# A change to a kernel

A Trainium2 kernel in Tile for eight cores. Each change is traced through the code before it is run; then its result is given, and at the end why.

## The inputs

From the reference program:

~~~python
D_MODEL = 1024
BATCH = 1
SEQ = 1024
DEPTH = 1
CHUNK = 64
MEM_LEN = 256
Q_BLOCK = 128
FOX_HEADS = 8
FOX_HEAD_DIM = 64
FOX_WIDTH = FOX_HEADS * FOX_HEAD_DIM
FORGET_BIAS = 2.0
SSM_GROUP = 16
SSM_WIDTH = 512
SSM_GROUPS = SSM_WIDTH // SSM_GROUP
SSM_STATE = 64
DT_MIN = 1e-3
DT_MAX = 1e-1
CA_HEADS = 8
CA_HEAD_DIM = 64
CA_WIDTH = CA_HEADS * CA_HEAD_DIM
CA_LEFT_CHUNKS = 8
CA_BAND = (CA_LEFT_CHUNKS + 1) * CHUNK
REL_MIN = -(CHUNK - 1)
REL_MAX = 4 * CHUNK
N_REL = REL_MAX - REL_MIN + 1
N_BRANCH = 3
XA_HEADS = 4
XA_HEAD_DIM = D_MODEL // XA_HEADS
D_FF = 2816
CONV_WIDTH = 3
DN_ALPHA = (2 * DEPTH) ** 0.25
DN_BETA = (8 * DEPTH) ** -0.25
LN_EPS = 1e-5
NEG_INF = -1e30
_SPLITS = (FOX_WIDTH, FOX_WIDTH, FOX_WIDTH, FOX_HEADS, SSM_WIDTH,
           CA_WIDTH, CA_WIDTH, CA_WIDTH, D_MODEL, D_MODEL, D_MODEL)
N_IN = sum(_SPLITS)
kernel_name = "hybrid_fox_s5_chunkattn_deepnorm"
~~~

The reference program's inputs, by name, type and shape, before any split over the cores:

~~~text
x: bfloat16 [1, 1024, 1024]
mem: bfloat16 [1, 256, 1024]
w_in: bfloat16 [1, 1024, 6664]
b_in: bfloat16 [1, 6664]
ssm_lambda_re: bfloat16 [1, 32, 64]
ssm_lambda_im: bfloat16 [1, 32, 64]
ssm_log_dt: bfloat16 [1, 32]
ssm_b_re: bfloat16 [1, 32, 64, 16]
ssm_b_im: bfloat16 [1, 32, 64, 16]
ssm_c_re: bfloat16 [1, 32, 16, 64]
ssm_c_im: bfloat16 [1, 32, 16, 64]
ssm_d: bfloat16 [1, 512]
ca_rel_bias: bfloat16 [1, 8, 320]
w_fox_o: bfloat16 [1, 512, 1024]
w_ssm_glu: bfloat16 [1, 512, 2048]
w_ca_o: bfloat16 [1, 512, 1024]
w_o: bfloat16 [1, 1024, 1024]
xa_wq: bfloat16 [1, 1024, 1024]
xa_wkv: bfloat16 [1, 1024, 2048]
xa_wo: bfloat16 [1, 1024, 1024]
ffn_w_up: bfloat16 [1, 1024, 5632]
ffn_conv_w: bfloat16 [1, 3, 2816]
ffn_conv_b: bfloat16 [1, 2816]
ffn_w_down: bfloat16 [1, 2816, 1024]
ln_g: bfloat16 [1, 3, 1024]
ln_b: bfloat16 [1, 3, 1024]
~~~

## The kernel

This version passes the check below. Parts that the changes do not touch are left out, as marked.

~~~python
import math
from contextlib import ExitStack
import ml_dtypes
import numpy as np
import concourse.bass as bass
from concourse import mybir
from concourse.replica_groups import get_cc_xor_peer_info
AF = mybir.ActivationFunctionType
OP = mybir.AluOpType
AX = mybir.AxisListType
BF = mybir.dt.bfloat16
F32 = mybir.dt.float32
GROUPS = [list(range(8))]
ALPHA = 2.0 ** 0.25
EPS = 1e-5
NEG = -1e30
BIG = 3.0e38
MAGIC = 12582912.0
TWO_PI = 2.0 * math.pi
PI_F = 3.1415925
C_FQ, C_FK, C_FV, C_FF, C_SU, C_CQ, C_CK, C_CV, C_G = 0, 512, 1024, 1536, 1544, 2056, 2568, 3080, 3592
def input_shard_spec():
    all8 = ("core_a", "core_b", "hbm")
    quad = ("core_a", "core_b")
    return {
        "mem": (None, "hbm", None),
        "xa_wq": (None, None, quad),
        "xa_wo": (None, quad, None),
        "ssm_lambda_re": (None, all8, None),
        "ssm_lambda_im": (None, all8, None),
        "ssm_log_dt": (None, all8),
        "ssm_b_re": (None, all8, None, None),
        "ssm_b_im": (None, all8, None, None),
        "ssm_c_re": (None, all8, None, None),
        "ssm_c_im": (None, all8, None, None),
        "ssm_d": (None, all8),
        "ca_rel_bias": (None, all8, None),
    }
def _consts():
    eye = np.eye(128, dtype=np.float32)
    i = np.arange(128)
    cm = np.where(i[:, None] >= i[None, :], 0.0, NEG).astype(np.float32)
    return np.concatenate([eye, cm, eye[::-1]], axis=1).astype(ml_dtypes.bfloat16)
def _fconsts():
    f = np.zeros((128, 260), np.float32)
    f[:, 0:257] = np.arange(257)[None, :]
    f[:64, 258] = 1.0
    f[64:, 258] = -1.0
    return f.astype(ml_dtypes.bfloat16)
def kernel(tc, ins, outs):
    nc = tc.nc
    out = outs[0]
    V, S, G, PE, SY = nc.vector, nc.scalar, nc.gpsimd, nc.tensor, nc.sync
    es = ExitStack()
    with es, nc.allow_non_contiguous_dma(reason="small per-core slices"), nc.allow_low_precision(
        reason="bf16 activations"
    ):
        def table(name):
            tc.keep_in_program_order(S.preload_act_table_set(name))
        pers = es.enter_context(tc.sbuf_pool(name="pers", bufs=1))
        w1 = es.enter_context(tc.sbuf_pool(name="w1", bufs=3))
        wa = es.enter_context(tc.sbuf_pool(name="wa", bufs=1))
        w16 = wa.tile([128, 8192], BF, tag="w", name="w16")
        used = [0]
        def carve(n):
            used[0] += n
            assert used[0] <= 8192
            return w16[:, used[0] - n : used[0]]
        ctab = nc.inline_tensor(_consts(), name="ctab")
        ftab = nc.inline_tensor(_fconsts(), name="ftab")
        cst = pers.tile([128, 384], BF, name="cst")
        SY.dma_start(out=cst[:, 0:128], in_=ctab[:, 0:128])
        ident, cmask, flip = (cst[:, 128 * k : 128 * (k + 1)] for k in range(3))
        w_in = ins["w_in"][0].rearrange("(k p) n -> p k n", p=128)
        b_in = ins["b_in"]
        oT_r = pers.tile([128, 8, 128], BF, name="oT_r")
        gy_r = pers.tile([128, 8, 64], BF, name="gy_r")
        gate_r = pers.tile([128, 8, 384], BF, name="gate_r")
        xa_r = pers.tile([128, 8, 2048], BF, name="xa_r")
        x_own = pers.tile([128, 1024], BF, name="x_own")
        tbT = pers.tile([128, 1024], BF, name="tbT")
        vecs = pers.tile([128, 128], F32, name="vecs")
        epst = pers.tile([128, 1], F32, name="epst")
        V.memset(epst[:], EPS / (ALPHA * ALPHA))
        wup = ins["ffn_w_up"][0].rearrange("(k p) n -> p k n", p=128)
        wdn = ins["ffn_w_down"][0].rearrange("(m p) n -> p m n", p=128)
        chunks = {}
        def load(name, pool, dep=None):
            t = pool.tile([128, 8192], BF, tag="w", name=name)
            if dep is not None:
                V.tensor_copy(out=t[:, 0:1], in_=dep)
            if name in ("g1", "a0"):
                V.tensor_copy(out=t[:, 0:1], in_=oT_r[:, 0, 0:1])
            kind, i = name[0], int(name[1:])
            if kind in "ga":
                n = min(1024, 2816 - 1024 * i)
                c0 = 1024 * i + (2816 if kind == "g" else 0)
                tv = t[:, 0 : 8 * n].rearrange("p (k n) -> p k n", k=8)
                SY.dma_start(out=tv, in_=wup[:, :, c0 : c0 + n])
            else:
                n = min(8, 22 - 8 * i)
                tv = t[:, 0 : 1024 * n].rearrange("p (m n) -> p m n", m=n)
                SY.dma_start(out=tv, in_=wdn[:, 8 * i : 8 * i + n, :])
            chunks[name] = tv
        with tc.sbuf_pool(name="A", bufs=1) as A, tc.psum_pool(name="PA", bufs=1) as PA:
            def ps_s(nm):
                return PA.tile([128, 1024], F32, tag="s", bufs=2, name=nm)
            def ps_mm(nm):
                return PA.tile([128, 512], F32, tag="mm", bufs=2, name=nm)
            def ps_mmb(nm):
                return PA.tile([128, 1024], BF, tag="mm", bufs=2, name=nm)
            def t4(shape, dt, nm):
                return A.tile(shape, dt, tag="t4", bufs=4, name=nm)
            def b2(shape, nm):
                return A.tile(shape, BF, tag="b2", bufs=6, name=nm)
            xT = A.tile([128, 8, 1024], BF, name="xT")
            wqk = carve(2048).rearrange("p (k a c) -> p k a c", k=8, a=2)
            wv = carve(1040).rearrange("p (k c) -> p k c", k=8)
            wsu = carve(512).rearrange("p (k c) -> p k c", k=8)
            wg = A.tile([128, 8, 384], BF, name="wg")
            rb = A.tile([1, 320], BF, name="rb")
            G.dma_start(out=rb[:], in_=ins["ca_rel_bias"][0])
            lamrow = A.tile([8, 128], BF, name="lamrow")
            for q, nm in enumerate(("ssm_lambda_re", "ssm_lambda_im")):
                G.dma_start(
                    out=lamrow[4 * q : 4 * q + 4, :].rearrange("g (h p) -> g h p", h=2),
                    in_=ins[nm][0].unsqueeze(1).to_broadcast([4, 2, 64]),
                )
            ldt = A.tile([128, 4], BF, name="ldt")
            G.dma_start(out=ldt[:], in_=ins["ssm_log_dt"][0].partition_broadcast(128))
            ft = A.tile([128, 260], BF, name="ft")
            G.dma_start(out=ft[:], in_=ftab[:, :])
            er = b2([1, 768], "er")
            er_d = nc.dram_tensor("er_d", [1, 768], BF)
            V.tensor_copy(out=er[:, 384:703], in_=rb[:, 318::-1])
            V.tensor_copy(out=er[:, 0:384], in_=rb[:, 319:320].to_broadcast([1, 384]))
            V.tensor_copy(out=er[:, 703:768], in_=rb[:, 0:1].to_broadcast([1, 65]))
            G.dma_start(out=er_d[:, :], in_=er[:])
            nidx = ft[:, 0:257]
            sgn = A.tile([128, 1], F32, name="sgn")
            V.tensor_copy(out=sgn[:], in_=ft[:, 258:259])
            def x_t(j):
                SY.dma_start_transpose(out=xT[:, j, :], in_=ins["x"][0, :, 128 * j : 128 * j + 128])
            for j in range(8):
                x_t(j)
            pids, pidg = S.partition_id(), G.partition_id()
            pid = SY.partition_id()
            pidv = V.partition_id()
            def load_qk(a, E, p):
                for c0, c in ((0, (C_FQ, C_FK)[a]), (64, (C_CQ, C_CK)[a])):
                    E.dma_start(out=wqk[:, :, a, c0 : c0 + 64], in_=w_in[:, :, bass.ds(c + p * 64, 64)])
            load_qk(1, S, pids)
            load_qk(0, SY, pid)
            SY.dma_start(out=cst[:, 128:384], in_=ctab[:, 128:384])
            SY.dma_start(out=wsu, in_=w_in[:, :, bass.ds(C_SU + pid * 64, 64)])
            S.dma_start(out=wv[:, :, 0:64], in_=w_in[:, :, bass.ds(C_FV + pids * 64, 64)])
            S.dma_start(out=wv[:, :, 64:128], in_=w_in[:, :, bass.ds(C_CV + pids * 64, 64)])
            S.dma_start(out=wv[:, :, 128:129], in_=w_in[:, :, bass.ds(C_FF + pids, 1)])
            bvb = A.tile([128, 130], BF, name="bvb")
            G.dma_start(out=bvb[:, 128:129], in_=b_in[0, bass.ds(C_FF + pidg, 1)].partition_broadcast(128))
            rows = A.tile([4, 128], BF, name="rows")
            for c0, c1 in ((0, C_FQ), (64, C_CQ)):
                G.dma_start(
                    out=rows[0:2, c0 : c0 + 64],
                    in_=b_in[0, c1 : c1 + 1024].rearrange("(a w) -> a w", w=512)[:, bass.ds(pidg * 64, 64)],
                )
            for gp in range(2):
                G.dma_start(
                    out=rows[2 + gp : 3 + gp, :].rearrange("a (j c) -> a j c", j=4),
                    in_=b_in[:, bass.ds(C_SU + pidg * 64 + 32 * gp, 32)].unsqueeze(1).to_broadcast([1, 4, 32]),
                )
            G.dma_start(out=bvb[:, 0:64], in_=b_in[0, bass.ds(C_FV + pidg * 64, 64)].partition_broadcast(128))
            G.dma_start(out=bvb[:, 64:128], in_=b_in[0, bass.ds(C_CV + pidg * 64, 64)].partition_broadcast(128))
            bmr = b2([128, 640], "bmr")
            G.dma_start(out=bmr[:], in_=bass.AP(tensor=er_d, offset=0, ap=[[1, 128], [1, 640]]))
            xaw = w1.tile([128, 8, 1024], BF, tag="w", name="xaw")
# ... lines 177 to 182 left out
            craw = A.tile([64, 4, 64], BF, name="craw")
# ... lines 184 to 188 left out
            xb = A.tile([128, 4, 16], BF, name="xb")
            yb0 = A.tile([128, 4, 16], BF, name="yb0")
# ... lines 191 to 196 left out
            drow = A.tile([2, 128], BF, name="drow")
# ... lines 198 to 207 left out
            crow = A.tile([123, 128], BF, name="crow")
# ... lines 209 to 217 left out
            wglu = w1.tile([128, 4, 2048], BF, tag="w", name="wglu")
            SY.dma_start(out=wglu[:], in_=ins["w_ssm_glu"][0].rearrange("(k p) n -> p k n", p=128))
            wfc = w1.tile([128, 8, 1024], BF, tag="w", name="wfc")
            SY.dma_start(out=wfc[0:64], in_=ins["w_fox_o"][0].rearrange("(r p) n -> p r n", p=64))
            SY.dma_start(out=wfc[64:128], in_=ins["w_ca_o"][0].rearrange("(r p) n -> p r n", p=64))
            qT = A.tile([128, 1024], BF, name="qT")
            kTf = A.tile([128, 1024], BF, name="kTf")
            kTc = A.tile([128, 1024], BF, name="kTc")
            vall = A.tile([128, 8, 128], BF, name="vall")
            ffl = A.tile([128, 8], F32, name="ffl")
            wrev = A.tile([128, 4, 7, 32], BF, name="wrev")
            gst = A.tile([128, 4, 257], BF, name="gst")
# ... lines 230 to 233 left out
            def sm4(nm, k=4):
                return A.tile([128, k], F32, name="s5_" + nm)
            tpl = PA.tile([128, 1024], BF, tag="tp", bufs=1, name="lamtp")
# ... lines 237 to 241 left out
            dt_ = sm4("dt")
            S.activation(out=dt_[:], in_=ldt[:], func=AF.Exp)
            z, r1, tm = sm4("z"), sm4("r1"), sm4("tm")
            V.tensor_tensor(out=z[:], in0=lr[:], in1=dt_[:], op=OP.mult)
            V.tensor_tensor(out=r1[:], in0=li, in1=dt_[:], op=OP.mult)
            def frac(o, t, tmp, E=V):
                E.tensor_scalar(out=tmp, in0=t, scalar1=MAGIC, scalar2=MAGIC, op0=OP.add, op1=OP.subtract)
                E.tensor_tensor(out=o, in0=t, in1=tmp, op=OP.subtract)
# ... lines 250 to 255 left out
            th, em1 = sm4("th"), sm4("em1")
            S.activation(out=th[:], in_=z[:], func=AF.Tanh, scale=0.5)
            mg, pw, pwr, pwt = (A.tile([128, 5, 4], F32, name="pw%d" % k) for k in range(4))
            for t in range(5):
                V.tensor_scalar(out=mg[:, t, :], in0=z[:], scalar1=float(t), scalar2=None, op0=OP.mult)
                V.tensor_scalar(out=pw[:, t, :], in0=r1[:], scalar1=float(t), scalar2=None, op0=OP.mult)
            S.activation(out=mg[:], in_=mg[:], func=AF.Exp)
            frac(pwr[:], pw[:], pwt[:])
            cosT = A.tile([128, 4, 257], BF, name="cosT")
            sinT = A.tile([128, 4, 257], BF, name="sinT")
            sn, sh = (A.tile([128, 5, 4], F32, name="sn%d" % k) for k in range(2))
            ar, ai = (A.tile([128, 5, 4], F32, name="ap%d" % k) for k in range(2))
# ... lines 268 to 270 left out
            def s5_tables():
                for g in range(4):
                    V.tensor_scalar(out=psi[:, g, :], in0=nidx, scalar1=pwr[:, 4, g : g + 1], scalar2=None, op0=OP.mult)
                frac(psr[:], psi[:], psr[:])
                tc.keep_in_program_order(S.activation(out=sn[:], in_=pwr[:], func=AF.Sin, scale=W2P))
                S.activation(out=sh[:], in_=pwr[:], func=AF.Sin, scale=0.5 * W2P)
                S.activation(out=sinT[:], in_=psr[:], func=AF.Sin, scale=W2P)
                S.activation(out=psi[:], in_=psr[:], func=AF.Sin, scale=0.5 * W2P)
                G.tensor_tensor(out=psi[:], in0=psi[:], in1=psi[:], op=OP.mult)
            s5_tables()
            pk = ps_s("k")
            vps = [ps_mm("v"), ps_mm("v"), PA.tile([128, 512], F32, tag="o", bufs=1, name="v")]
            for kt in range(8):
                for h in range(2):
                    sl = slice(512 * h, 512 * h + 512)
                    PE.matmul(pk[:, sl], lhsT=wqk[:, kt, 1, :], rhs=xT[:, kt, sl], start=kt == 0, stop=kt == 7)
                for rt in range(8):
                    c0 = 129 * (rt % 3)
# ... lines 289 to 296 left out
                if kt == 5:
                    tp = PA.tile([128, 1024], BF, tag="tp", bufs=1, name="vtp")
                    PE.transpose(tp[:, 0:4], rows[:], ident[0:4, 0:4])
                    tc.keep_in_program_order(V.tensor_copy(out=vecs[:, 32:36], in_=tp[:, 0:4]))
                    bq, bk = vecs[:, 32:33], vecs[:, 33:34]
                    bq8 = A.tile([128, 1], F32, name="bq8")
                    V.tensor_scalar(out=bq8[:], in0=bq, scalar1=0.125, scalar2=None, op0=OP.mult)
            def v_src(j):
                n = min(3, 8 - 3 * j)
                return n, slice(3 * j, 3 * j + n), vps[j][:, 0 : 129 * n].rearrange("p (r c) -> p r c", c=129)
            for j in range(3):
                n, rs_, src = v_src(j)
# ... lines 309 to 313 left out
            lsg = A.tile([128, 8], F32, name="lsg")
            lst = A.tile([128, 8], F32, name="lst")
            V.scalar_tensor_tensor(out=lst[:], in0=ffl[:], scalar=-1.0, in1=ffl[:], op0=OP.mult, op1=OP.max)
            S.activation(out=lst[:], in_=lst[:], func=AF.Exp, scale=-1.0)
            S.activation(out=lst[:], in_=lst[:], func=AF.Ln, bias=1.0)
            V.tensor_scalar(out=lsg[:], in0=ffl[:], scalar1=0.0, scalar2=-1.0, op0=OP.min, op1=OP.mult)
            V.tensor_tensor(out=lsg[:], in0=lsg[:], in1=lst[:], op=OP.add)
            parts = []
            rem = lsg
            for k in range(3):
                pt = A.tile([128, 8], BF, name="lsp%d" % k)
                V.tensor_copy(out=pt[:], in_=rem[:])
                parts.append(pt)
                if k < 2:
                    nr = A.tile([128, 8], F32, name="lsr%d" % k)
                    V.tensor_tensor(out=nr[:], in0=rem[:], in1=pt[:], op=OP.subtract)
                    rem = nr
            def k_out(E, dst, r0, h, b):
                sl, rr = slice(512 * h, 512 * h + 512), slice(r0, r0 + 64)
                if E is S:
                    S.activation(out=dst[rr, sl], in_=pk[rr, sl], func=AF.Identity, bias=b[rr], scale=1.0)
                else:
                    V.tensor_scalar(out=dst[rr, sl], in0=pk[rr, sl], scalar1=b[rr], scalar2=None, op0=OP.add)
            k_out(V, kTc, 64, 0, bk)
            k_out(S, kTc, 64, 1, bk)
            def queries(h):
                pq = ps_s("q") if h else ps_mm("q")
                sl = slice(512 * h, 512 * h + 512)
                for kt in range(8):
                    PE.matmul(pq[:, 0:512], lhsT=wqk[:, kt, 0, :], rhs=xT[:, kt, sl], start=kt == 0, stop=kt == 7)
                if h == 1:
                    V.tensor_scalar(
                        out=qT[:, sl], in0=pq[:, 0:512], scalar1=bq, scalar2=0.125, op0=OP.add, op1=OP.mult
                    )
                else:
                    S.activation(out=qT[:, sl], in_=pq[:, 0:512], func=AF.Identity, bias=bq8[:], scale=0.125)
            queries(1)
            k_out(S, kTf, 0, 0, bk)
# ... lines 352 to 358 left out
            bm = A.tile([128, 640], BF, name="bm")
            for c0, c1 in ((0, 512), (512, 640)):
                ps = ps_mm("bm")
                PE.matmul(ps[:, 0 : c1 - c0], lhsT=flip, rhs=bmr[:, c0:c1], start=True, stop=True)
                S.copy(out=bm[:, c0:c1], in_=ps[:, 0 : c1 - c0])
            table("exp_and_others")
            V.memset(bm[0:64, 576:640], NEG)
            V.memset(bm[64:128, 0:64], NEG)
            ncum = A.tile([128, 1024], F32, name="ncum")
            ones1 = A.tile([128, 1], F32, name="ones1")
# ... lines 369 to 390 left out
            H1 = A.tile([128, 4, 4, 16], BF, name="H1")
            H2 = A.tile([128, 4, 4, 16], BF, name="H2")
            XCb = A.tile([128, 64], BF, name="XCb")
            dvec = A.tile([128, 2], F32, name="dvec")
            def s5_weights():
# ... lines 396 to 401 left out
                XC = A.tile([128, 64], F32, name="XC")
                YC = A.tile([128, 64], F32, name="YC")
# ... lines 404 to 424 left out
                def cmul(o, a, b, c, d, sub, tmp):
                    V.tensor_tensor(out=o, in0=a, in1=b, op=OP.mult)
                    V.tensor_tensor(out=tmp, in0=c, in1=d, op=OP.mult)
                    V.tensor_tensor(out=o, in0=o, in1=tmp, op=OP.subtract if sub else OP.add)
# ... lines 429 to 432 left out
                yb = A.tile([128, 4, 16], F32, name="yb")
                V.tensor_scalar(out=yb[0:64], in0=yb0[0:64], scalar1=-1.0, scalar2=None, op0=OP.mult)
                V.tensor_copy(out=yb[64:128], in_=yb0[64:128])
                cr4, ci4, ct4 = (A.tile([128, 4, 4], F32, name="c4%d" % k) for k in range(3))
# ... lines 437 to 443 left out
                def over_c(a_):
                    return a_.rearrange("p t g -> p g t").unsqueeze(3).to_broadcast([128, 4, 4, 16])
                def over_t(a_):
                    return a_.unsqueeze(2).to_broadcast([128, 4, 4, 16])
# ... lines 448 to 540 left out
            def s5_u():
# ... lines 542 to 554 left out
                for gp in range(2):
                    S.activation(
                        out=u[:, gp, :],
                        in_=ps[:, 256 * gp : 256 * gp + 256],
                        func=AF.Identity,
                        bias=vecs[:, 34 + gp : 35 + gp],
                        scale=1.0,
                    )
            def s5_toep():
# ... lines 564 to 598 left out
            def s5_v(gp):
                pv = ps_mm("v")
                pvs = ps_mm("vs")
                for hf in range(2):
# ... lines 603 to 610 left out
                    )
                gs = slice(2 * gp, 2 * gp + 2)
                V.tensor_tensor(
                    out=wst[:, gs, :], in0=pv[:].rearrange("p (g n) -> p g n", g=2), in1=cosT[:, gs, 1:257], op=OP.mult
# ... lines 615 to 664 left out
            def s5_g():
                gb, ga, gy = ccx.pop(), ccx.pop(), ccx.pop()
                S.activation(out=ga[:], in_=ga[:], func=AF.Tanh)
                V.scalar_tensor_tensor(out=gy[:], in0=ga[:], scalar=1.0, in1=gb[:], op0=OP.add, op1=OP.mult)
                cc = ccx[0]
                inc = cc.remote_dma_broadcast_einops(
                    gy_r[:], gy[:], remote_sem=cc.sems[0], rearrange="R (S m) (t f) -> S (m t) R f", sizes={"f": 64}
                )
                ccx.append(inc)
            gate = A.tile([128, 8, 3, 128], BF, name="gate")
            hb = A.tile([128, 3], F32, name="hb")
            def conv_rows():
                tp = ps_mmb("ctp2")
                PE.transpose(tp[:, 0:123], crow[:], ident[0:123, 0:123])
                V.tensor_copy(out=vecs[:, 0:32], in_=tp[:, 91:123])
                V.tensor_copy(out=vecs[:, 36:124], in_=tp[:, 0:88])
                V.tensor_scalar(out=hb[:], in0=tp[:, 88:91], scalar1=0.5, scalar2=None, op0=OP.mult)
            def gates(a, h):
# ... lines 683 to 689 left out
                S.activation(
                    out=dst, in_=ps[:].rearrange("p (s f) -> p s f", s=4), func=AF.Tanh, scale=0.5, bias=hb[:, a : a + 1]
                )
                G.tensor_scalar(
                    out=dst, in0=dst, scalar1=0.5 / ALPHA, scalar2=0.5 / ALPHA, op0=OP.mult, op1=OP.add
                )
            wo = w1.tile([128, 8, 1024], BF, tag="w", name="wo")
            gyT = t4([128, 4, 128], BF, "gyT")
            def glu_t():
                tp = ps_mmb("gytp")
                gyv = gy_r[:].rearrange("p r f -> p (r f)")
                for k in range(4):
                    PE.transpose(tp[:, 128 * k : 128 * k + 128], gyv[:, 128 * k : 128 * k + 128], ident)
                V.tensor_scalar(
                    out=gyT[:].rearrange("p k r -> p (k r)"), in0=tp[:, 0:512], scalar1=0.25, scalar2=None, op0=OP.mult
                )
            def glu(h):
                pg, pv = ps_mm("yg"), ps_mm("yv")
                for ps, c0 in ((pg, 1024), (pv, 0)):
                    for q in range(4):
                        c = c0 + 512 * h + 128 * q
                        for k in range(4):
# ... lines 712 to 715 left out
                            if q == 0 and k == 0:
                                tc.keep_in_program_order(mm)
                tg = b2([128, 512], "tg")
                S.activation(out=tg[:], in_=pg[:], func=AF.Tanh)
                V.scalar_tensor_tensor(
                    out=tbT[:, 512 * h : 512 * h + 512], in0=tg[:], scalar=1.0, in1=pv[:], op0=OP.add, op1=OP.mult
                )
            def gates_x():
                cc = ccx[0]
                ccx.append(cc.remote_dma_broadcast_einops(
                    gate_r[:],
                    gate[:].rearrange("p s a f -> p s (a f)"),
                    remote_sem=cc.sems[1],
                    rearrange="R p S f -> S p R f",
                ))
            oT = A.tile([128, 8, 128], BF, name="oT")
            st = {}
            items = [(i, (br,)) for i in (7, 6, 5, 4) for br in (1, 0)] + [(i, (0, 1)) for i in (3, 2, 1, 0)]
            NI = len(items)
            def span(i, br):
                b0 = 0 if br == 0 else max(0, i - 4)
                return b0, i - b0 + 1
            def att_s(k):
# ... lines 739 to 758 left out
                sp = A.tile([128, 1024], F32, tag="sp", bufs=2, name="sp")
                p = b2([128, 1024], "p")
                mx = A.tile([128, 2], F32, tag="mx", bufs=4, name="mx")
                sm = A.tile([128, 2], F32, tag="sm", bufs=4, name="sm")
                rs = A.tile([128, 2], F32, tag="rs", bufs=6, name="rs")
                for br in brs:
                    b0, nb = span(i, br)
                    o, n = 512 * (len(brs) > 1 and br), 128 * nb
                    bias = ncum[:, 0:n] if br == 0 else bm[:, 128 * (b0 - i + 4) : 128 * (b0 - i + 4) + n]
                    V.tensor_tensor_reduce(
                        out=sp[:, o : o + n], in0=ps[:, o : o + n], in1=bias, scale=-1.0, scalar=BIG, op0=OP.add,
                        op1=OP.min, accum_out=mx[:, br : br + 1],
                    )
                po = 0
                for br in brs:
                    b0, nb = span(i, br)
                    o, n = 512 * (len(brs) > 1 and br), 128 * nb
                    S.activation(
                        out=p[:, po : po + n], in_=sp[:, o : o + n], func=AF.Exp, bias=mx[:, br : br + 1], scale=-1.0,
                        accum_out=sm[:, br : br + 1],
                    )
                    po += n
                c = slice(brs[0], brs[-1] + 1)
                V.reciprocal(out=rs[:, c], in_=sm[:, c])
                st[k] = [p, rs]
            def att_t(k):
# ... lines 785 to 788 left out
                if k >= NI - 2:
                    tp = PA.tile([128, 2048], BF, tag="s", bufs=2, name="ptp")
                else:
                    tp = PA.tile([128, 1024], BF, tag="tp", bufs=1, name="ptp")
# ... lines 793 to 800 left out
            def att_o(k):
                i, brs = items[k]
                p, rs, pt = st[k]
                if len(brs) > 1 or brs[0] == 1:
                    st["o"] = PA.tile([128, 512], F32, tag="o", bufs=1, name="ops")
                    st["on"] = A.tile([128, 128], BF, tag="on", bufs=2, name="on")
                ops, on = st["o"], st["on"]
                po = 0
                for br in brs:
                    b0, nb = span(i, br)
                    for b in range(nb):
# ... lines 812 to 819 left out
                        po += 128
                sl = slice(64 * brs[0], 64 * brs[-1] + 64)
                if len(brs) == 1:
                    V.tensor_scalar(
                        out=on[:, sl], in0=ops[:, sl], scalar1=rs[:, brs[0] : brs[0] + 1], scalar2=None, op0=OP.mult
                    )
                else:
# ... lines 827 to 833 left out
            def att_f(k):
                i, brs = items[k]
                if len(brs) > 1 or brs[0] == 0:
                    tp = PA.tile([128, 1024], BF, tag="tp", bufs=1, name="otp")
                    PE.transpose(tp[:, 0:128], st["on"][:], ident)
                    S.copy(out=oT[:, i, :], in_=tp[:, 0:128])
            def warm_a():
                ps = ps_mm("warm")
                for _ in range(2):
                    tc.keep_in_program_order(
                        PE.matmul(ps[:], lhsT=ident, rhs=qT[:, 0:512], start=True, stop=True, skip_group_check=True)
                    )
            def glu_a():
                cc = ccx[0]
                cc.wait_inc(cc.sems[0], ccx[2], acquire=[gy_r[:]])
                glu_t()
            fill = [
                [lambda: queries(0), xa_1, s5_weights],
                [xa_2, xa_3],
                [xa_4, s5_toep, conv_rows],
                [lambda: s5_v(0), lambda: gates(0, 0)],
                [lambda: s5_v(1), s5_scan],
                [lambda: gates(0, 1)],
                [s5_y, lambda: gates(1, 0)],
                [s5_g, lambda: gates(1, 1)],
                [lambda: gates(2, 0)],
                [],
                [lambda: gates(2, 1), gates_x],
                [],
            ]
            s5_u()
            att_s(0)
            att_s(1)
            for k in range(NI):
                if k + 2 < NI:
                    att_s(k + 2)
                if k >= 2:
                    att_f(k - 2)
                for f in fill[k]:
                    f()
                att_t(k)
                if k >= 1:
                    att_o(k - 1)
                if k >= NI - 2:
                    warm_a()
            att_f(NI - 2)
            att_o(NI - 1)
            glu_a()
            warm_a()
            att_f(NI - 1)
            cc, inc0, inc, inc1 = ccx
            inc2 = cc.remote_dma_broadcast_einops(oT_r[:], oT[:], remote_sem=cc.sems[2], rearrange="R p S f -> S p R f")
            glu(0)
            glu(1)
            cc.wait_inc(cc.sems[1], inc1, acquire=[gate_r[:]])
            cc.wait_inc(cc.sems[2], inc2, acquire=[oT_r[:]])
            cc.wait_inc(cc.sems[3], inc0, acquire=[xa_r[:]])
            V.tensor_tensor(
                out=tbT[:], in0=tbT[:], in1=gate_r[:].rearrange("p r f -> p (r f)")[:, 1024:2048], op=OP.mult
            )
            ccs.close()
        with tc.sbuf_pool(name="B", bufs=1, reuse_waits="tile") as B, tc.psum_pool(name="PB", bufs=1, reuse_waits="tile") as PB, tc.sbuf_pool(
            name="w2", bufs=2, reuse_waits="tile"
        ) as w2:
            def bank(nm):
                return PB.tile([128, 512], F32, tag="b", bufs=6, name=nm)
            def tpb(nm):
                return PB.tile([128, 1024], BF, tag="tpb", bufs=2, name=nm)
            for c in ("g1", "g2"):
                load(c, w2)
            lnrow = B.tile([128, 2, 1024], BF, name="lnrow")
            SY.dma_start(out=lnrow[:, 0, :], in_=ins["ln_g"][0, 2].partition_broadcast(128))
            SY.dma_start(out=lnrow[:, 1, :], in_=ins["ln_b"][0, 2].partition_broadcast(128))
            gt = gate_r[:].rearrange("p r f -> p (r f)")
            mT = B.tile([128, 8, 128], BF, name="mT")
            mTf = mT[:].rearrange("p k r -> p (k r)")
            for h in range(2):
                pf, pc = bank("ya"), bank("yc")
                for q in range(4):
                    dt = 4 * h + q
                    for k in range(8):
                        for ps, a in ((pf, 0), (pc, 64)):
                            PE.matmul(
                                ps[:, 128 * q : 128 * q + 128],
                                lhsT=wfc[a : a + 64, k, 128 * dt : 128 * dt + 128],
                                rhs=oT_r[a : a + 64, k, :],
                                start=(q == 0 and k == 0),
                                stop=k == 7,
                                skip_group_check=True,
                            )
                ta = B.tile([128, 512], BF, tag="ta", bufs=2, name="ta")
                tc_ = B.tile([128, 512], BF, tag="tc", bufs=2, name="tc_")
                sl = slice(512 * h, 512 * h + 512)
                V.tensor_tensor(out=ta[:], in0=pf[:], in1=gt[:, 512 * h : 512 * h + 512], op=OP.mult)
                V.tensor_tensor(out=ta[:], in0=ta[:], in1=tbT[:, sl], op=OP.add)
                V.tensor_tensor(out=tc_[:], in0=pc[:], in1=gt[:, 2048 + 512 * h : 2560 + 512 * h], op=OP.mult)
                V.tensor_tensor(out=mTf[:, sl], in0=ta[:], in1=tc_[:], op=OP.add)
            for c in ("a0", "a1"):
                load(c, w1)
            table("natural_log_exp_and_others")
            def ln_stats(st, nm):
                mv = B.tile([128, 2], F32, name="mv" + nm)
                V.bn_aggr(out=mv[:], in_=st[:].rearrange("p a b -> p (a b)"))
                rstd = B.tile([128, 1], F32, name="rstd" + nm)
                S.activation(out=rstd[:], in_=mv[:, 1:2], func=AF.Ln, bias=epst[:], scale=1.0)
                S.activation(out=rstd[:], in_=rstd[:], func=AF.Exp, scale=-0.5)
                return mv, rstd
            SEG = ((0, 512), (512, 256), (768, 256))
            def warm(n, rhs):
                ps = bank("warm")
                for _ in range(n):
                    PE.matmul(ps[:], lhsT=ident, rhs=rhs, start=True, stop=True, skip_group_check=True)
            def seg_stats(pss, st, j):
                V.bn_stats(out=st[:, j, :], in_=pss[j][:, 0 : SEG[j][1]])
            def layer_norm(pss, st, nm, out_t):
                mv, rstd = ln_stats(st, nm)
                nmr = B.tile([128, 1], F32, name="nmr" + nm)
                def dve(seg, c, w):
                    c0 = SEG[seg][0] + c
                    V.tensor_scalar(
                        out=out_t[:, c0 : c0 + w], in0=pss[seg][:, c : c + w], scalar1=mv[:, 0:1], scalar2=rstd[:],
                        op0=OP.subtract, op1=OP.mult,
                    )
                def act(seg, c, w):
                    c0 = SEG[seg][0] + c
                    S.activation(
                        out=out_t[:, c0 : c0 + w], in_=pss[seg][:, c : c + w], func=AF.Identity, scale=rstd[:], bias=nmr[:]
                    )
                dve(0, 0, 128)
                V.scalar_tensor_tensor(
                    out=nmr[:], in0=mv[:, 0:1], scalar=-1.0, in1=rstd[:], op0=OP.mult, op1=OP.mult
                )
                act(1, 0, 256)
                dve(0, 128, 128)
                dve(0, 256, 256)
                act(2, 0, 256)
            def to_T(z_t, nm, k, dst):
                tps = [tpb("tp" + nm) for _ in range(2)]
                for c in range(8):
                    kt = (c % 2) * 4 + c // 2
                    tp = tps[c % 2]
                    c0 = 128 * (c // 2)
                    PE.transpose(tp[:, c0 : c0 + 128], z_t[:, 128 * kt : 128 * kt + 128], ident)
                for c in range(8):
                    kt = (c % 2) * 4 + c // 2
                    gcol = vecs[:, 8 * k + kt : 8 * k + kt + 1]
                    bcol = vecs[:, 16 + 8 * k + kt : 17 + 8 * k + kt]
                    c0 = 128 * (c // 2)
                    src = tps[c % 2][:, c0 : c0 + 128]
                    if c % 2 == 0:
                        V.tensor_scalar(out=dst(kt), in0=src, scalar1=gcol, scalar2=bcol, op0=OP.mult, op1=OP.add)
                    else:
                        S.activation(out=dst(kt), in_=src, func=AF.Identity, scale=gcol, bias=bcol)
            pss = []
            st1 = B.tile([128, 3, 6], F32, name="st1")
            for j, (c0, w) in enumerate(SEG):
                ps = bank("h1")
                pss.append(ps)
                PE.matmul(ps[:, 0:w], lhsT=ident, rhs=x_own[:, c0 : c0 + w], start=True, stop=False)
                for k in range(8):
                    PE.matmul(ps[:, 0:w], lhsT=mT[:, k, :], rhs=wo[:, k, c0 : c0 + w], start=False, stop=k == 7)
                seg_stats(pss, st1, j)
            load("a2", w1)
            warm(7, mTf[:, 0:512])
            z1 = B.tile([128, 1024], BF, name="z1")
            layer_norm(pss, st1, "1", z1)
            x1T = B.tile([128, 8, 128], BF, name="x1T")
            to_T(z1, "1", 0, lambda kt: x1T[:, kt, :])
            pm = B.tile([128, 4, 256], BF, name="pm")
            pmT = B.tile([128, 8, 128], BF, name="pmT")
            mx4, sm4_, rs4 = (B.tile([128, 4], F32, name="x4%d" % k) for k in range(3))
            korder = [(c % 2) * 4 + c // 2 for c in range(8)]
            for hd in range(4):
                c = slice(hd, hd + 1)
                ps = bank("xs")
                for n_, k in enumerate(korder):
                    PE.matmul(
                        ps[:, 0:256].rearrange("p (r c) -> p r c", r=2),
                        lhsT=x1T[:, k, :],
                        rhs=xa_r[:, 2 * hd : 2 * hd + 2, 128 * k : 128 * k + 128],
                        start=n_ == 0,
                        stop=n_ == 7,
                    )
                V.tensor_reduce(out=mx4[:, c], in_=ps[:, 0:256], axis=AX.X, op=OP.max)
                V.tensor_scalar(out=mx4[:, c], in0=mx4[:, c], scalar1=-1.0 / 16.0, scalar2=None, op0=OP.mult)
                S.activation(
                    out=pm[:, hd, :], in_=ps[:, 0:256], func=AF.Exp, bias=mx4[:, c], scale=1.0 / 16.0,
                    accum_out=sm4_[:, c],
                )
                V.tensor_scalar(out=rs4[:, c], in0=sm4_[:, c], scalar1=ALPHA, scalar2=None, op0=OP.mult)
                V.reciprocal(out=rs4[:, c], in_=rs4[:, c])
                V.tensor_scalar(out=pm[:, hd, :], in0=pm[:, hd, :], scalar1=rs4[:, c], scalar2=None, op0=OP.mult)
            pss = []
            for c0, w in SEG:
                ps = bank("h2")
                for c in range(0, w, 128):
# ... lines 1030 to 1040 left out
            st2 = B.tile([128, 3, 6], F32, name="st2")
# ... lines 1042 to 1049 left out
            z2 = B.tile([128, 1024], BF, name="z2")
            layer_norm(pss, st2, "2", z2)
            x2T = B.tile([128, 8, 130], BF, name="x2T")
            to_T(z2, "2", 1, lambda kt: x2T[:, kt, 2:130])
            pss = []
            def h3_x(j):
                c0, w = SEG[j]
                ps = bank("h3") if j == 2 else PB.tile([128, 512], F32, tag="tpb", bufs=2, name="h3")
                for c in range(0, w, 128):
                    PE.matmul(
                        ps[:, c : c + 128], lhsT=x2T[:, (c0 + c) // 128, 2:130], rhs=ident,
                        start=c == 0, stop=False, skip_group_check=True,
                    )
                pss.append(ps)
            h3_x(0)
            h3_x(1)
            table("gelu_apprx_tanh_and_others")
            hal = B.tile([128, 8, 2], BF, name="hal")
            hal_r = B.tile([128, 9, 16], BF, name="hal_r")
            V.memset(hal_r[:, 0, :], 0.0)
            V.tensor_copy(out=hal[:], in_=x2T[:, :, 128:130])
            with tc.collective(replica_groups=GROUPS, shared_outs=[hal_r[:, 1:9, :]], sems=1) as cc:
                inc = cc.remote_dma_broadcast_einops(
                    hal_r[:, 1:9, :], hal[:].rearrange("p k r -> p (k r)"), remote_sem=cc.sems[0], repeat="R p f -> S p R f"
                )
                cc.wait_inc(cc.sems[0], inc, acquire=[hal_r[:, 1:9, :]])
            V.tensor_copy(
                out=x2T[:, :, 0:2],
                in_=hal_r[:, bass.ds(pidv, 1), :].rearrange("p a (k r) -> p (a k) r", k=8),
            )
            gT_ = B.tile([128, 22, 128], BF, name="gT_")
            hT = B.tile([128, 22, 128], BF, name="hT")
            for m in range(22):
                if m % 4 == 0:
                    ps = bank("g")
                ci, cm_ = divmod(m, 8)
                wch = chunks["g%d" % ci]
                for k in range(8):
                    PE.matmul(
                        ps[:, 128 * (m % 4) : 128 * (m % 4) + 128],
                        lhsT=wch[:, k, 128 * cm_ : 128 * cm_ + 128],
                        rhs=x2T[:, k, 2:130],
                        start=(m % 4 == 0 and k == 0),
                        stop=k == 7,
                        skip_group_check=True,
                    )
                if m % 4 == 3 or m == 21:
                    m0 = m - m % 4
                    n = 128 * (m - m0 + 1)
                    S.activation(
                        out=gT_[:, m0 : m + 1, :].rearrange("p a b -> p (a b)"), in_=ps[:, 0:n], func=AF.Copy, scale=1.0 / ALPHA
                    )
            for c, p in (("d0", wa), ("d1", w2), ("d2", w2)):
                load(c, p)
            cw = vecs[:, 36:102]
            cb = vecs[:, 102:124]
            for m in range(22):
                ci, cm_ = divmod(m, 8)
                wch = chunks["a%d" % ci]
                ps = bank("a")
                for k in range(8):
                    PE.matmul(
                        ps[:, 0:130], lhsT=wch[:, k, 128 * cm_ : 128 * cm_ + 128], rhs=x2T[:, k, :], start=k == 0, stop=k == 7
                    )
                if m % 2 == 0:
                    t0 = B.tile([128, 2, 128], F32, tag="cv", bufs=3, name="t0")
                    t1 = B.tile([128, 2, 128], BF, tag="ge", bufs=3, name="t1")
                tq = t0[:, m % 2, :]
                S.activation(
                    out=tq, in_=ps[:, 0:128], func=AF.Identity, scale=cw[:, m : m + 1], bias=cb[:, m : m + 1]
                )
                V.scalar_tensor_tensor(
                    out=tq, in0=ps[:, 1:129], scalar=cw[:, 22 + m : 23 + m], in1=tq, op0=OP.mult, op1=OP.add
                )
                V.scalar_tensor_tensor(
                    out=tq, in0=ps[:, 2:130], scalar=cw[:, 44 + m : 45 + m], in1=tq, op0=OP.mult, op1=OP.add
                )
                if m % 2 == 1:
                    S.activation(out=t1[:], in_=t0[:], func=AF.Gelu_apprx_tanh)
                    eng = G if m < 16 else V
                    eng.tensor_tensor(out=hT[:, m - 1 : m + 1, :], in0=t1[:], in1=gT_[:, m - 1 : m + 1, :], op=OP.mult)
            table("natural_log_exp_and_others")
            fin_r = w1.tile([128, 7, 1024], BF, tag="w", name="fin_r")
            tc.keep_in_program_order(V.memset(fin_r[:], 0.0))
            st = B.tile([128, 3, 6], F32, name="st3")
            h3_x(2)
            for j, m0, m1 in ((0, 0, 18), (1, 0, 18), (0, 18, 22), (1, 18, 22), (2, 0, 22)):
                c0, w = SEG[j]
                for m in range(m0, m1):
                    ci, cm_ = divmod(m, 8)
                    PE.matmul(
                        pss[j][:, 0:w], lhsT=hT[:, m, :], rhs=chunks["d%d" % ci][:, cm_, c0 : c0 + w],
                        start=False, stop=m == 21, skip_group_check=True,
                    )
                if m1 == 22:
                    seg_stats(pss, st, j)
            mv, rstd = ln_stats(st, "3")
            fin = B.tile([128, 1024], BF, name="fin")
            t3 = B.tile([128, 1024], F32, name="t3")
            for q in range(4):
                sl = slice(256 * q, 256 * q + 256)
                src = pss[0][:, 256 * q : 256 * q + 256] if q < 2 else pss[q - 1][:, 0:256]
                V.scalar_tensor_tensor(
                    out=t3[:, sl], in0=src, scalar=mv[:, 0:1], in1=lnrow[:, 0, sl], op0=OP.subtract, op1=OP.mult
                )
                tc.keep_in_program_order(V.scalar_tensor_tensor(
                    out=fin[:, sl], in0=t3[:, sl], scalar=rstd[:], in1=lnrow[:, 1, sl], op0=OP.mult, op1=OP.add
                ))
            ov = out[0].rearrange("(r p) f -> p r f", p=128)
            with tc.collective(replica_groups=GROUPS, shared_outs=[fin_r[:]], sems=4) as cc:
                for arm in tc.SwitchCoreId([mybir.EngineType.Pool], n=128):
                    rank = arm.logical % 8
                    home = arm.logical - rank
                    if rank == 0:
                        cc.wait_entry_barrier(synchronizes=[fin_r[:]])
                    for q in range(4):
                        sl = slice(256 * q, 256 * q + 256)
                        if rank == 0:
                            total = sum(get_cc_xor_peer_info(home + p, p).peer_dma_mask.bit_count() for p in range(1, 8))
                            cc.wait_inc(cc.sems[q], total, acquire=[fin_r[:, :, sl]])
                        else:
                            to = get_cc_xor_peer_info(arm.logical, rank)
                            cc.remote_dma(
                                fin_r[:, rank - 1, sl], fin[:, sl], remote_sem=cc.sems[q], pid=to.peer_pid,
                                routing_id=to.peer_routing_id, dma_engine_mask=to.peer_dma_mask,
                            )
            for h in range(2):
                sl = slice(512 * h, 512 * h + 512)
                S.dma_start(out=ov[:, 0, sl], in_=fin[:, sl])
            for q in range(4):
                sl = slice(256 * q, 256 * q + 256)
                SY.dma_start(out=ov[:, 1:8, sl], in_=fin_r[:, :, sl])
~~~

## The check

Each version is built for the chip and then run in the instruction-level simulator with its race detector on. The run must end, and the outputs must be finite and agree with the reference within bounds. A version can fail by a data race, a semaphore race, a deadlock, NaN or inf, wrong values, a read of memory that it has not written, or a refusal by the build. The simulator fills memory that was never written with NaN and refuses most reads of bytes that still belong to an earlier tile. Tile gives a tile its slot at its first write; tiles of one tag take their slots in the order in which the code first writes them, while other ready work may be reordered; a deadlock over slots is found when the kernel is built. The race detector takes semaphore waits and drains, with what follows from them, as order. Queue order serves between TensorE's matmuls and transposes, except in the row-tile case below; on another engine it does not order a compute instruction's write after an earlier compute instruction's read, whatever the distance. It also counts as data races, when nothing orders them, two engines on one PSUM bank and 32-partition quadrant, reads included; two matmuls from different row tiles of one tiling mode into one bank and quadrant; and two Pool instructions in which different Q7 cores both read or both write the same 16 partitions, the cores being counted from each operand's start partition. A wait on an engine's compute instruction covers its earlier compute instructions. Most reads of SBUF or PSUM bytes last written under another tensor's name are refused, padding included.

## Change 1, to the kernel above

~~~diff
--- before.py
+++ after.py
@@ -80,8 +80,6 @@
         x_own = pers.tile([128, 1024], BF, name="x_own")
         tbT = pers.tile([128, 1024], BF, name="tbT")
         vecs = pers.tile([128, 128], F32, name="vecs")
-        epst = pers.tile([128, 1], F32, name="epst")
-        V.memset(epst[:], EPS / (ALPHA * ALPHA))
         wup = ins["ffn_w_up"][0].rearrange("(k p) n -> p k n", p=128)
         wdn = ins["ffn_w_down"][0].rearrange("(m p) n -> p m n", p=128)
         chunks = {}
@@ -935,8 +933,9 @@
                 mv = B.tile([128, 2], F32, name="mv" + nm)
                 V.bn_aggr(out=mv[:], in_=st[:].rearrange("p a b -> p (a b)"))
                 rstd = B.tile([128, 1], F32, name="rstd" + nm)
-                S.activation(out=rstd[:], in_=mv[:, 1:2], func=AF.Ln, bias=epst[:], scale=1.0)
-                S.activation(out=rstd[:], in_=rstd[:], func=AF.Exp, scale=-0.5)
+                G.tensor_scalar(
+                    out=rstd[:], in0=mv[:, 1:2], scalar1=EPS / (ALPHA * ALPHA), scalar2=-0.5, op0=OP.add, op1=OP.pow
+                )
                 return mv, rstd
             SEG = ((0, 512), (512, 256), (768, 256))
             def warm(n, rhs):
@@ -1149,9 +1148,9 @@
             for q in range(4):
                 sl = slice(256 * q, 256 * q + 256)
                 src = pss[0][:, 256 * q : 256 * q + 256] if q < 2 else pss[q - 1][:, 0:256]
-                V.scalar_tensor_tensor(
+                tc.keep_in_program_order(V.scalar_tensor_tensor(
                     out=t3[:, sl], in0=src, scalar=mv[:, 0:1], in1=lnrow[:, 0, sl], op0=OP.subtract, op1=OP.mult
-                )
+                ))
                 tc.keep_in_program_order(V.scalar_tensor_tensor(
                     out=fin[:, sl], in0=t3[:, sl], scalar=rstd[:], in1=lnrow[:, 1, sl], op0=OP.mult, op1=OP.add
                 ))
@@ -1173,9 +1172,8 @@
                                 fin_r[:, rank - 1, sl], fin[:, sl], remote_sem=cc.sems[q], pid=to.peer_pid,
                                 routing_id=to.peer_routing_id, dma_engine_mask=to.peer_dma_mask,
                             )
-            for h in range(2):
-                sl = slice(512 * h, 512 * h + 512)
-                S.dma_start(out=ov[:, 0, sl], in_=fin[:, sl])
+            for c0, c1 in ((0, 512), (512, 768), (768, 1024)):
+                S.dma_start(out=ov[:, 0, c0:c1], in_=fin[:, c0:c1])
             for q in range(4):
                 sl = slice(256 * q, 256 * q + 256)
                 SY.dma_start(out=ov[:, 1:8, sl], in_=fin_r[:, :, sl])
~~~

### Trace

1. The hunks in order.
 - Hunk 1 removes the persistent tile `epst` ([128,1] F32) and its `V.memset`.
 - Hunk 2, in `ln_stats`: two ScalarE activations (Ln with `bias=epst[:]`, then Exp with scale -0.5) become one `G.tensor_scalar` from `mv[:, 1:2]` into `rstd[:]`, add then pow. It touches `mv1/2/3` and `rstd1/2/3` in pool `B`.
 - Hunk 3 wraps the `t3` instruction in `tc.keep_in_program_order`. It touches `t3`, `pss`, `mv`, `lnrow`.
 - Hunk 4 replaces two stores of `fin` halves by three stores, columns 0:512, 512:768, 768:1024 of `ov[:, 0, ...]`.

2. Removed `epst`. Does any printed line still name it? The only printed read was `bias=epst[:]`, which hunk 2 removes with it. The left-out lines cannot be inspected; `ln_stats` is the place that used the eps constant, and all printed norm calls (`layer_norm(pss, st1, ...)`, `layer_norm(pss, st2, ...)`, `ln_stats(st, "3")`) go through it. Pool `pers` loses a 4-byte column per partition (plus padding), so space only falls. `V.memset` of `epst` signalled nothing except that read. Closed.

3. Is the new instruction legal for its engine and memory? GpSimd may not touch PSUM, as the Trainium skill states in its PSUM page. The input `mv` is `B.tile([128, 2], F32, ...)`, the output `rstd` is `B.tile([128, 1], F32, ...)`, and `B` is opened by `tc.sbuf_pool`. Both are SBUF. The column `mv[:, 1:2]` starts 4 bytes into the row, a multiple of the fp32 size. Scalars are two immediates, both fp32. Other Pool `tensor_scalar` code is printed in `gates`, with mult and add.
 The operator pair is add, pow. The Trainium skill does not say which engines take pow. The instruction is an ordinary elementwise one with float operands on the software-programmed engine, and no printed rule refuses it. This stays as the residual risk of a build refusal.

4. Are the values right? `bn_aggr` gives mean in column 0 and variance in column 1; the later code reads `mv[:, 0:1]` as the mean. Before: exp(-0.5 * ln(1.0 * var + eps')), eps' = 1e-5 / sqrt 2 = 7.07e-6. After: (var + 7.07e-6) ** -0.5. These are the same function. The base cannot be negative, since variance is nonnegative and eps' positive, so pow gives no NaN and at most about 376. The operand order matters: op0 gives in0 + scalar1, op1 gives that raised to scalar2, as `op0=OP.add, op1=OP.mult` is used in `queries`. A reversed order is not requested anywhere. Finite and in agreement.

5. Who writes `mv` and who reads `rstd`, and are they ordered across engines? First trip, "1": V `bn_aggr` writes `mv1`, G reads column 1 and writes `rstd1`. V `dve(0, 0, 128)` reads `rstd1` as scalar2, V writes `nmr1` from `mv1` and `rstd1`, then S `act(1, 0, 256)` reads `rstd1` and `nmr1`. Tile traces each as a read after write and emits the wait: V to G for `mv`, G to V and G to S for `rstd`. Middle trip "2": names `mv2`, `rstd2`, the same pattern. Last trip "3": G writes `rstd3`, V reads it in four `fin` instructions. Could a stale write overlap? Each call has its own tile name, and `rstd` is now written once instead of twice, so the earlier in-place write after read is gone. The bytes of `rstd` get all 128 partitions, one column, before any read. Closed by `out=rstd[:]`.

6. Pool neighbours of the new instruction. Before "1" there is Pool work from phase A such as `gates`; before "3" come `hT` products for m < 16 and the halo collective. Does a Pool pair let different Q7 cores meet on one group of 16 partitions? The new operands both start at partition 0 over 128 rows, so core k works on 16k to 16k+15 in each. The preceding printed Pool products `hT[:, m - 1 : m + 1, :]` also start at partition 0. No Pool instruction reads what this one writes; `rstd` consumers are V and S. After "3" the Pool stream enters `tc.SwitchCoreId([mybir.EngineType.Pool], n=128)`, which sends `fin`; `fin` needs V, V needs `rstd3`, `rstd3` is produced by G earlier than the switch. Does that close a cycle? `rstd3` needs `mv3`, which needs `seg_stats` on V, PE matmuls and `hT`. None of these needs an instruction behind the switch. The entry barrier and `cc.wait_inc` lie inside the arms, after it. No cycle.

7. ScalarE tables. `table("natural_log_exp_and_others")` stands before the first norm and before the last. Exp is still used after the first, in `func=AF.Exp, bias=mx4[:, c]`, with its set loaded. The Identity activations in `layer_norm` are filler present in every set, by the Trainium skill's ScalarE activation page's account of cheap functions. After the second load no Ln or Exp is printed, so that load is idle time and not an error in values. Does any PSUM bank lose an ordering with the removed activations? They read and wrote SBUF only. Closed.

8. Hunk 3: `keep_in_program_order` on `t3`. Kept V instructions at the end of the kernel are now memset `fin_r`, then t3(q=0), fin(0), t3(1), fin(1), up to t3(3), fin(3). Can this order be unsatisfiable? t3(0) needs `mv3`, `pss[0]` and `lnrow`; fin(0) needs t3(0) and `rstd3`; t3(1) waits behind fin(0), which waits on G, not on any later V instruction. `mv3` comes from `bn_aggr`, traced before t3(0). Sources: q = 0 gives `pss[0][:, 0:256]`, q = 1 gives 256:512, q = 2 gives `pss[1][:, 0:256]`, q = 3 gives `pss[2][:, 0:256]`; the columns match SEG. Those banks were finished by PE with stop at m = 21 and are not rewritten, with V the only later reader. No bank conflict and no slot is awaited.

9. Hunk 4: stores (0,512), (512,768), (768,1024). Together they cover 1024 columns with no overlap, as the halves did. Each reads `fin` written by V: columns 0:512 need fin(0), fin(1); 512:768 fin(2); 768:1024 fin(3). Tile waits on each writer. The destination `ov[:, 0, c0:c1]` is row block 0; the `SY` stores write `ov[:, 1:8, sl]`, row blocks 1 to 7, so DRAM does not overlap. The remote sends also read `fin`; read against read does not conflict. One extra DMA on the ACT queue, two fp-narrow shapes of 128 partitions, legal.

10. Weighing. No race, deadlock, unwritten read or changed value follows from any step. The riskiest new access is the Pool read of `mv[:, 1:2]` feeding `rstd`, closed by both being SBUF tiles whose cross-engine dependencies Tile tracks. The one open point is whether pow is accepted on Pool. The forecast is that the version passes, with a refusal by the build as the remaining chance.

Verdict before the run: it passes the check (chance of passing: 88 in 100).

### Result

The version was refused by the build.

~~~text
AssertionError: tensor_scalar on nc.gpsimd: op0=add and op1=pow must each be one of bypass, add, subtract, mult, max, min, is_equal, is_gt, is_ge, is_le, is_lt, the Pool engine's TENSOR_SCALAR op set (neuron-cc: NCC_IXCG966 "Instruction engine check failed (Pool)"; a bit-vector op pair is a Vector-engine-only form there, NCC_IBIR766). not_equal and the bit-vector ops run on nc.vector.tensor_scalar; divide, pow, mod and abs_max on neither engine's tensor_scalar
~~~

## Trying a fix

The message refuses one instruction: `tensor_scalar` on `nc.gpsimd` with `op0=add`, `op1=pow`. Its list for Pool admits `add` but not `pow`, and it adds that `pow` runs on neither engine's `tensor_scalar`, so moving the line to `V` would not cure it. Hunk 2 set this off in `ln_stats`; it is the only printed `OP.pow`, and serves norms 1, 2 and 3. Step 3 named this as a risk and left it open. A repair must supply (var + eps) to the power -0.5 from accepted operations. The add can stay on Pool with an immediate, so `epst` stays removed. Only the power returns to ScalarE, as `Ln`, then `Exp` with scale -0.5, both in the set `natural_log_exp_and_others`, which `table` still loads before norm 1 and again before norm 3.

~~~diff
--- before.py
+++ after.py
@@ -935,6 +935,8 @@
                 rstd = B.tile([128, 1], F32, name="rstd" + nm)
                 G.tensor_scalar(
-                    out=rstd[:], in0=mv[:, 1:2], scalar1=EPS / (ALPHA * ALPHA), scalar2=-0.5, op0=OP.add, op1=OP.pow
-                )
+                    out=rstd[:], in0=mv[:, 1:2], scalar1=EPS / (ALPHA * ALPHA), scalar2=None, op0=OP.add
+                )
+                S.activation(out=rstd[:], in_=rstd[:], func=AF.Ln)
+                S.activation(out=rstd[:], in_=rstd[:], func=AF.Exp, scale=-0.5)
                 return mv, rstd
             SEG = ((0, 512), (512, 256), (768, 256))
~~~

No `pow` remains, and `add` with one immediate is in the accepted set. `Ln` sees variance plus a positive constant, so the result is that of the kernel before the change. The new Pool to ScalarE edge on `rstd` is a dependency that Tile tracks, and no space is added. The kept order of `t3` and the three stores closed in the trace; a fault hidden there, or a refusal of `scalar2=None` on Pool, is the small remaining risk. Chance of passing: 91 in 100.

The patched version passed the check.

The run confirms that `add` with `scalar2=None` is accepted on Pool, and that hunks 3 and 4 pass together with the patch; the patched version was not run on a chip. The patch cures the fault. It gives up the single Pool instruction: ScalarE again does `Ln` and `Exp`, now behind a Pool add, while `epst` stays removed. The add could also stand on `V`, next to `bn_aggr`.

## Why change 1 failed

The deciding rule comes from the build's message: `op0` and `op1` of a `tensor_scalar` on `nc.gpsimd` must each be in the Pool engine's operator set, and `pow` is on neither engine's `tensor_scalar`. The operands here, F32 tiles of the SBUF pool `B`, are not the complaint. Before the change `ln_stats` formed the power from two ScalarE activations, `AF.Ln` and `AF.Exp`, so no `tensor_scalar` had to supply it.

On a chip. The build refuses this version, so no program exists and nothing reaches a chip.

The trace in hindsight. Step 3 went wrong. It reached the right line and asked whether pow is legal there, but then argued that the instruction is "an ordinary elementwise one with float operands on the software-programmed engine, and no printed rule refuses it". That let the absence of a rule stand for permission. Step 10 kept the open point only as a remaining chance, at 88 for a pass.

The printed code gave a warning. The printed Pool arithmetic uses only mult and add: `op0=OP.mult, op1=OP.add` in `gates`, and `op=OP.mult` in `s5_tables` and for `hT`. Before the change, no printed instruction on any engine uses `OP.pow`, and the passing `ln_stats` forms the inverse square root with Ln and Exp on ScalarE. Step 3's comparison with `gates` covered the engine and the instruction but not the operator.

Step 4's arithmetic holds: 7.07e-6 to the power -0.5 is about 376. Step 7 calls the second table load idle; in the patched version norm "3" uses `Ln` and `Exp` after it, so that load is needed again.

To carry over. When a change moves arithmetic into a `tensor_scalar`, check each of `op0` and `op1` against what the chosen engine accepts, and not only memory, dtype and shape; in a `tensor_scalar`, `pow` is refused on `nc.vector` as well as on `nc.gpsimd`. An operator used nowhere else in the printed kernel, such as `OP.pow` here, is an open question that should weigh heavily in the forecast.
